# A change to a kernel

A Trainium2 kernel in Tile. Each change is traced through the code before it is run; then its result is given, and at the end why.

## The inputs

From the reference program:

~~~python
D_MODEL = 1024
BATCH = 1
SEQ = 1024
DEPTH = 2
N_MIXERS = 2
NORM_EPS = 1e-5
DILATED_GROUPS = ((128, 1), (512, 4), (2048, 16))
N_GROUPS = len(DILATED_GROUPS)
ATTN_HEADS = 8
HEAD_DIM = D_MODEL // ATTN_HEADS
ATTN_WIDTH = ATTN_HEADS * HEAD_DIM
ATTN_IN = N_GROUPS * 3 * ATTN_WIDTH
ATTN_BLOCK = 128
ROPE_THETA = 10000.0
GLA_HEADS = 4
GLA_KEY_DIM = D_MODEL // 2
GLA_VAL_DIM = D_MODEL
GLA_DK = GLA_KEY_DIM // GLA_HEADS
GLA_DV = GLA_VAL_DIM // GLA_HEADS
GLA_GATE_RANK = 16
GLA_GATE_NORMALIZER = 16.0
GLA_CHUNK = 64
GLA_IN = 2 * GLA_KEY_DIM + 2 * GLA_VAL_DIM + GLA_GATE_RANK
D_FF = 4 * D_MODEL
kernel_name = "hybrid_dilated_attn_gla_sqrelu"
_drawn_inputs = setup_inputs
def setup_inputs(seed: int = 0) -> dict:
    key = jax.random.key(seed)
    ks = jax.random.split(key, 16)
    n_attn = (DEPTH + 1) // N_MIXERS
    n_gla = DEPTH // N_MIXERS
    def w(k, shape, fan_in):
        return jax.random.normal(k, shape, jnp.float32) * (fan_in ** -0.5)
    def gain(k, shape):
        return 1.0 + 0.02 * jax.random.normal(k, shape, jnp.float32)
    return {
        "x": jax.random.normal(ks[0], (BATCH, SEQ, D_MODEL), jnp.float32),
        "norm_mix_w": gain(ks[1], (DEPTH, D_MODEL)),
        "norm_mlp_w": gain(ks[2], (DEPTH, D_MODEL)),
        "final_norm_w": gain(ks[3], (D_MODEL,)),
        "attn_w_in": w(ks[4], (n_attn, D_MODEL, ATTN_IN), D_MODEL),
        "attn_w_out": w(ks[5], (n_attn, ATTN_WIDTH, D_MODEL), ATTN_WIDTH),
        "gla_w_in": w(ks[6], (n_gla, D_MODEL, GLA_IN), D_MODEL),
        "gla_w_gate_up": w(ks[7], (n_gla, GLA_GATE_RANK, GLA_KEY_DIM), GLA_GATE_RANK),
        "gla_b_gate": 0.02 * jax.random.normal(ks[8], (n_gla, GLA_KEY_DIM), jnp.float32),
        "gla_norm_w": gain(ks[9], (n_gla, GLA_DV)),
        "gla_w_out": w(ks[10], (n_gla, GLA_VAL_DIM, D_MODEL), GLA_VAL_DIM),
        "mlp_w_up": w(ks[11], (DEPTH, D_MODEL, D_FF), D_MODEL),
        "mlp_w_down": w(ks[12], (DEPTH, D_FF, D_MODEL), D_FF),
    }
def setup_inputs(seed=0):
    import zlib
    import numpy as np
    out = dict(_drawn_inputs(seed))
    spreads = {}
    factors = {'norm_mix_w': 2.924,
     'final_norm_w': 9.054,
     'gla_b_gate': 8.0,
     'gla_norm_w': 20.291,
     'norm_mlp_w': 2.728}
    for name, (base, spread) in spreads.items():
        noise = np.random.default_rng([zlib.crc32(name.encode()), seed]).standard_normal(out[name].shape)
        drawn = base * np.exp(spread * noise) if base else spread * noise
        out[name] = __import__('jax').numpy.asarray(drawn.astype(out[name].dtype))
    for name, factor in factors.items():
        out[name] = (out[name] * factor).astype(out[name].dtype)
    return out
~~~

## The kernel

This version passes the check below. Parts that the changes do not touch are left out, as marked.

~~~python
import math
from collections import deque
from contextlib import ExitStack
import concourse.bass as bass
import concourse.tile as tile
from concourse import mybir
from concourse._compat import with_exitstack
F32 = mybir.dt.float32
F32R = mybir.dt.float32r
BF16 = mybir.dt.bfloat16
U32 = mybir.dt.uint32
AF = mybir.ActivationFunctionType
OP = mybir.AluOpType
# ... lines 14 to 16 left out
P = 128
D = 1024
S = 1024
NB = S // P
KT = D // P
HEADS = 8
HD = 128
AW = HEADS * HD
NG = 3
FF = 4096
EPS = 1e-5
GH = 4
DK = 128
DV = 256
RANK = 16
CH = 64
GNORM = 16.0
NEG = -1e30
RAW = 4
@with_exitstack
def hybrid_trunk(ctx, tc, x, norm_mix, norm_mlp, norm_fin, a_in, a_out, g_in, g_up, g_b, g_nw,
                 g_out, m_up, m_down, tab, msk, gmask, ident_d, out):
    nc = tc.nc
    pe, act, dve, pool, sp = nc.tensor, nc.scalar, nc.vector, nc.gpsimd, nc.sync
    cst = ctx.enter_context(tc.tile_pool(name="cst", bufs=1))
    wk = ctx.enter_context(tc.tile_pool(name="wk", bufs=1))
    psp = ctx.enter_context(tc.tile_pool(name="psp", bufs=8, space=PSUM))
    drp = ctx.enter_context(tc.tile_pool(name="drp", bufs=1, space=DRAM))
    ctx.enter_context(tc.manual_schedule())
    def h8(shape, dt, name):
        return wk.tile(shape, dt, name=name, tag="h8", bufs=12)
    def k4(shape, dt, name):
        return wk.tile(shape, dt, name=name, tag="k4", bufs=25)
    def t2(shape, dt, name):
        return wk.tile(shape, dt, name=name, tag="t2", bufs=8)
    def r6(shape, name):
        return wk.tile(shape, F32, name=name, tag="r6", bufs=1)
    def sm(shape, name):
        return wk.tile(shape, F32, name=name, tag="sm", bufs=19)
    def bank(name):
        return psp.tile([P, 512], F32, name=name, tag="ps", bufs=8)
# ... lines 58 to 61 left out
    def later(n, fn):
        timed.append((now[0] + n, fn))
# ... lines 64 to 70 left out
    def tick():
        now[0] += 1
        run_due()
        for _ in range(rate[0]):
            if steps:
                steps.popleft()()
        W.pump()
    def faster(n):
        rate[0] = n
    def settle():
        while timed:
            now[0] += 1
            run_due()
    def drain_steps():
        while steps:
# ... lines 86 to 88 left out
    class Weights:
        def __init__(self):
            self.slots = []
            self.scales = []
            self.ndma = 0
            self.nprep = 0
# ... lines 95 to 100 stand in the diff
        def add(self, src, scale=None):
            self.slots.append(src)
            self.scales.append(scale)
        def dma(self):
            n = self.ndma
            if n < len(self.slots):
                self.ndma += 1
                src = self.slots[n]
                self.raws[n] = k4([P] + list(src.shape[1:]), F32, "raw")
                sp.dma_start(self.raws[n], src)
        def prep(self, eng=pool):
            n = self.nprep
            while self.ndma <= n:
                self.dma()
            src, scale = self.raws.pop(n), self.scales[n]
            self.nprep += 1
            hi = k4(list(src.shape), F32R, "whi")
            lo = k4(list(src.shape), F32R, "wlo")
            if scale is None:
                act.activation(hi, src, AF.Copy)
                eng.tensor_tensor(lo, src, hi.bitcast(F32), op=OP.subtract)
            else:
                act.activation(hi, src, AF.Copy, scale=scale)
# ... lines 124 to 130 stand in the diff
                self.prep(dve)
            if n > 0:
                self.prep(self.second)
        def take(self, n):
            while self.nprep < self.used + n:
                self.prep(dve)
            got = [self.parts.pop(i) for i in range(self.used, self.used + n)]
# ... lines 138 to 141 left out
    W = Weights()
    def cols(w, c0, n, k0=0, nk=KT):
        return w.rearrange("(kt p) c -> p kt c", p=P)[:, k0:k0 + nk, c0:c0 + n]
    def add_rows(w, k0, scale=None):
        for k in range(2):
            W.add(w[P * (k0 + k):P * (k0 + k + 1), :], None if scale is None else scale[:, k:k + 1])
    a_in, a_out, g_in, g_out = a_in[0], a_out[0], g_in[0], g_out[0]
# ... lines 149 to 152 left out
        sp.dma_start(t, bass.AP(tensor=row.tensor, offset=row.offset, ap=[[0, P], [1, D]]))
        return t
    def mm3(ps, sh, sl, mh, ml, start, stop):
        pe.matmul(ps, sh, mh, start=start, stop=False)
        pe.matmul(ps, sh, ml, start=False, stop=False)
        pe.matmul(ps, sl, mh, start=False, stop=stop)
    def split(hi, lo, src, on_act=True):
# ... lines 160 to 163 left out
        dve.tensor_tensor(lo, src, hi.bitcast(F32), op=OP.subtract)
    def rstd_of(ss, n, scale):
# ... lines 166 to 168 left out
        dve.tensor_scalar(v, ss, scale, EPS, op0=OP.mult, op1=OP.add)
        act.activation(t, v, AF.Ln)
        act.activation(y, t, AF.Exp, scale=-0.5)
# ... lines 172 to 176 left out
    def row_rstd(rows):
        n = len(rows)
        ss = sm([P, n], "ss")
# ... lines 180 to 183 left out
    def norm_scale(rows, wbc, step=512, y=None):
# ... lines 185 to 192 left out
        ps = bank("pT").rearrange("p (k t) -> p k t", k=2)
# ... lines 194 to 198 left out
        def __init__(self, hi, lo):
            self.hi, self.lo = hi, lo
        @staticmethod
        def at(tiles, k):
            n = 4 // len(tiles)
            return tiles[k // n][:, k % n, :]
# ... lines 205 to 211 left out
    class Halves:
        def __init__(self, xs, wbc, up, spill):
            self.xs, self.wbc, self.up, self.spill = xs, wbc, up, spill
            self.xn, self.y = {}, {}
            one = lambda name, dt: [h8([P, 4, 512], dt, name)]
            self.one = one
            self.two = lambda name, dt: [k4([P, 2, 512], dt, name) for _ in range(2)]
            self.a = {}
        def rstd(self, p):
            self.y[p] = row_rstd([self.xs[p][:, 0, :], self.xs[p][:, 1, :]])
        def norm(self, p, step=512):
# ... lines 223 to 225 left out
        def turn(self, p, pairs=(0, 2, 1, 3)):
# ... lines 227 to 250 left out
        def cut(self, name, c):
            a = self.a
            src = {"a11": a.get((0, 0)), "a12": a.get((0, 1)), "a22": a.get((1, 1)),
                   "s1": getattr(self, "s1", None), "s2": getattr(self, "s2", None),
                   "s3": a.get((1, 0)), "s4": a.get((0, 1))}[name]
            self.split(name, src, c, self.one, self.two if name in ("s2", "s3", "s4") else self.one)
# ... lines 257 to 297 left out
        def finish(self):
# ... lines 299 to 359 left out
            up.load(4)
            up.product(2, P5)
            up.product(0, P3)
            up.fetch(3, "g", "d")
            up.product(1, P3)
            up.add(0, P3)
            up.squared(0, P3)
            up.sums(0)
        def finish_keys(self, low_rank):
            up, a = self.up, self.a
            P1, P2, P6, P5, P7, P4, P3 = range(7)
            def split(name, src, lo):
# ... lines 372 to 392 stand in the diff
            self.sum2(1)
            up.done(2, P1)
            go(2, P2)
            split("s2", self.s2, self.two)
# ... lines 397 to 437 stand in the diff
            up.done(2, P7)
            go(2, P4)
            up.add(2, P4)
            go(2, P3)
            up.add(2, P3)
            go(3, P6)
# ... lines 444 to 451 left out
    AHEAD = 4
    PARTS = ("ah", "al", "d", "gh", "gl", "bh", "bl")
    class Ahead:
        def __init__(self, take, raw, out):
            self.take, self.raw_tiles, self.out = take, raw, out
            self.todo = deque()
            self.behind = deque()
            for p in range(AHEAD):
                self.plan(p)
        def plan(self, p):
# ... lines 462 to 464 left out
            def load():
                r["x"] = self.raw_tiles()
                for k in range(2):
                    for c, src in self.take(p, k):
                        sp.dma_start(r["x"][k][:, :, c:c + src.shape[-1]], src)
# ... lines 470 to 476 left out
            def cut(hi, lo, src, *stored):
                act.activation(hi, src, AF.Copy)
                def rest():
                    dve.tensor_tensor(lo, src, hi.bitcast(F32), op=OP.subtract)
                    if stored:
                        put(*stored)
                self.behind.append(rest)
            def less(dst, a, b):
                dve.tensor_tensor(dst, a, b, op=OP.subtract)
            def one():
# ... lines 487 to 489 left out
            def two():
                pair("d")
                cut(o["d"][:, 0], o["d"][:, 1], block(1, 1), "d")
            def three():
                less(block(0, 0), block(0, 1), block(0, 0))
                less(block(0, 1), block(1, 1), block(0, 1))
                pair("bh", "bl")
                cut(o["bh"][:, 1], o["bl"][:, 1], block(0, 0))
            def four():
                less(block(1, 1), block(1, 1), block(0, 0))
                cut(o["bh"][:, 0], o["bl"][:, 0], block(1, 1), "bh", "bl")
            def five():
                less(block(1, 0), block(1, 0), block(1, 1))
                pair("gh", "gl")
                cut(o["gh"][:, 0], o["gl"][:, 0], block(0, 1))
            def six():
                cut(o["gh"][:, 1], o["gl"][:, 1], block(1, 0), "gh", "gl")
            self.todo.extend((load, one, two, three, four, five, six))
        def step(self):
            late = list(self.behind)
            self.behind.clear()
            for fn in late:
# ... lines 512 to 517 stand in the diff
        return [(DK * b, cols(g_in, 512 * b + DK * p, DK, 4 * k, 4)) for b in range(2)]
    def raw_k4():
        return [k4([P, 4, 256], F32, "praw") for _ in range(2)]
    NP = FF // 256
    ORDER = ("a12", "a11", "s1", "s2", "s4", "s3", "a22")
    KEEP = ("a11", "a12", "a22", "s1", "s2", "s3", "s4")
    class Up:
        OPERANDS = ("a11", "a12", "s2", "s1", "s3", "a22", "s4")
        flat = 3
        def __init__(self, i):
            self.w = m_up[i]
            self.ahead = wpre[i]
# ... lines 530 to 536 stand in the diff
                for k in range(2):
                    sp.dma_start(self.raw[p][k], cols(self.w, 256 * p, 256, 4 * k, 4))
        def fetch(self, p, *names):
            w = self.part.setdefault(p, {})
            for n in names:
                got = []
                for part in ("d",) if n == "d" else (n + "h", n + "l"):
                    t = self.two(F32R, "w" + part)
                    sp.dma_start(t.bitcast(F32), self.ahead[p][PARTS.index(part)]
                                 .rearrange("p (a b c) -> p a b c", a=2, b=4))
                    got.append(t)
                w[n] = got[0] if n == "d" else tuple(got)
        def cut(self, hi, lo, src):
            act.activation(hi, src, AF.Copy)
            self.remain(lambda: dve.tensor_tensor(lo, src, hi.bitcast(F32), op=OP.subtract))
        def remain(self, fn):
            fn()
        def two(self, dt, name):
            return k4([P, 2, 4, 128], dt, name)
        def stage(self, p, s):
            if p >= self.count:
                return
            if s != 5:
                r1, r2 = self.raw[p]
                b11, b12, b21, b22 = r1[:, :, :128], r1[:, :, 128:], r2[:, :, :128], r2[:, :, 128:]
# ... lines 562 to 593 left out
        def product(self, p, s, ks=range(4)):
# ... lines 595 to 645 left out
                dve.tensor_tensor(c, st["V"], st["e2"], op=OP.add)
# ... lines 647 to 657 left out
        def store(self, p, i, t):
            sp.dma_start(acts[p // 2][i:i + t.shape[1], p % 2].rearrange("i p c -> p i c"), t)
        def sums(self, p):
            st = self.st.pop(p)
            c11, c12, rb = st["c11"], st["c12"], st["rb"]
# ... lines 663 to 670 left out
        def run(self, tail):
# ... lines 672 to 677 left out
            self.sums(1)
            for p in range(3, NP):
                first = 2 if p == 3 else 0
                for s in range(first, 7):
                    self.product(p, s)
                    if s == first:
# ... lines 684 to 686 left out
                    if s == first + 1:
                        self.sums(p - 1)
                        self.load(p + 2)
                    if s > first and (p, s) != (3, 3):
                        self.done(p, s - 1)
# ... lines 692 to 698 stand in the diff
            self.h.clear()
        def end(self):
            self.done(NP - 1, 6)
            self.sums(NP - 1)
    act.preload_act_table_set("natural_log_exp_and_others")
    og = [drp.tile([S, NG, HD + 2], F32, name=f"og{h}") for h in range(HEADS)]
    oscr = drp.tile([S, D], F32, name="oscr")
    xscr = drp.tile([S, D], F32, name="xscr")
    xmid = drp.tile([S, D], F32, name="xmid")
    acts = [drp.tile([7, 2, P, 512], F32, name=f"acts{m}") for m in range(8)]
    vscr = drp.tile([S, NG, AW], F32, name="vscr")
    qks = [[drp.tile([P, 2, 512], F32, name=f"qks{h}_{i}") for i in range(2)] for h in range(GH)]
    gks = [drp.tile([P, 4, S], F32, name=f"gks{h}") for h in range(GH)]
    zscr, gscr, uscr = (drp.tile([S, D], F32, name=n) for n in ("zscr", "gscr", "uscr"))
    wpre = [[[drp.tile([P, 1024], F32, name=f"wp{i}_{p}_{n}") for n in PARTS] for p in range(AHEAD)] for i in range(3)]
    class Values:
        BLOCKS = ((1, 0), (0, 0), (0, 1), (1, 1), (1, 1), None, (1, 0))
        def __init__(self, w, first, put):
            self.w, self.first, self.put = w, first, put
            self.STEPS = 14 * len(first)
            self.h, self.raw, self.kept, self.cut, self.acc, self.c, self.t = {}, {}, {}, {}, {}, {}, {}
# ... lines 720 to 723 left out
        def load(self, n):
# ... lines 725 to 735 left out
        def prep(self, n):
            if n < self.STEPS:
                self.rounded(n)
                self.remain(n)
        def total(self, n):
# ... lines 741 to 766 left out
        def remain(self, n):
            hi, t = self.cut[n]
            lo = k4([P, 2, 512], F32R, "dl")
            dve.tensor_tensor(lo, t, hi.bitcast(F32), op=OP.subtract)
            self.cut[n] = hi, lo
        def product(self, n, blocks=range(4)):
# ... lines 773 to 777 left out
            th, tl = self.cut[n]
# ... lines 779 to 794 left out
        def add(self, name, s, t, g):
            c = self.c.pop((name, t))
            dve.tensor_tensor(c, self.acc[s][t], c, op=OP.add)
            half, quad = divmod({"c11": 0, "c12": 1, "c21": 2, "c22": 3}[name], 2)
            row = 512 * half + 128 * t
            sp.dma_start(self.put(g)[row:row + 128, 512 * quad:512 * quad + 512], c)
        def sums(self, n):
# ... lines 802 to 805 left out
            for t in (2 * m, 2 * m + 1):
                if q == 1:
                    self.copy("c11", "B", t)
                elif q == 2:
                    self.add("c11", "A", t, g)
                elif q == 3:
                    self.copy("c22", "B", t)
                elif q == 4:
                    self.copy("c12", "A", t)
                elif q == 5:
                    self.add("c12", "B", t, g)
                elif q == 6:
                    self.copy("c21", "A", t)
                    self.add("c22", "A", t, g)
        def step(self, n):
            self.sums(n)
# ... lines 822 to 827 stand in the diff
        agenda.setdefault(t, []).append((rank, fn))
    def advance():
        clock[0] += 1
        for _, fn in sorted(agenda.pop(clock[0], []), key=lambda e: e[0]):
            fn()
# ... lines 833 to 838 left out
    def load_values(g, h):
        v = k4([P, NB, HD], F32, "v")
# ... lines 841 to 850 left out
    scale = HD ** -0.5
    class Attention:
        def __init__(self, g, h, qT, kT):
            self.g, self.h, self.qT, self.kT, self.st = g, h, qT, kT, {}
        def scores(self, j):
            ps = bank("pS").rearrange("p (i k) -> p i k", i=2)
# ... lines 857 to 862 left out
        def soft(self, j):
            ps = self.st[j]
# ... lines 865 to 877 left out
        def turn(self, j):
            tile_, row = self.st[j]
            pt = tile_[:, 0, :].rearrange("p (i k) -> p i k", i=2)
            ps = bank("pP")
# ... lines 882 to 924 left out
        def __init__(self, h):
            self.h = h
            self.raw, self.part, self.t, self.st = {}, {}, {}, {}
            self.count = HEADS * NG
            self.w = a_in.rearrange("(kt p) (b c) -> p kt b c", p=P, c=AW)
            self.dst = {}
# ... lines 931 to 961 left out
        def remain(self, fn):
            if self.behind:
                at(clock[0] + 1, fn, 8)
            else:
                fn()
        behind = False
# ... lines 968 to 972 left out
                def fn():
                    e = t2([P, 512], F32, name)
                    act.activation(e, st[b], AF.Copy)
                    st[name] = e
# ... lines 977 to 1003 left out
            def begin():
                a.qT, a.kT = self.dst.pop((p, 0)), self.dst.pop((p, 1))
# ... lines 1006 to 1041 left out
        def load(half):
            rows[half] = merge_load(h, half)
        def start(half):
            part[half] = merge_weights(rows[half])
# ... lines 1046 to 1054 left out
        hi, lo = second(p // 2, kp)
# ... lines 1056 to 1059 left out
        hi, lo = second(half, kp)
        ps = bank("pT")
# ... lines 1062 to 1064 left out
    reached = set()
# ... lines 1066 to 1079 left out
        def load(half):
            rows[half] = merge_load(h, half)
# ... lines 1082 to 1086 left out
        for half in range(2):
# ... lines 1088 to 1185 left out
    ahead = Ahead(up_columns(0), raw_h8, wpre[0])
# ... lines 1187 to 1209 left out
        def __init__(self, o, src_x):
            self.o, self.n, self.src_x, self.loaded = o, 0, src_x, set()
            self.xs = [h8([P, 2, D], F32, "xs") for _ in range(4)]
            self.t = ([h8([P, 2, S], F32R, "oTh") for _ in range(2)], [h8([P, 2, S], F32R, "oTl") for _ in range(2)])
# ... lines 1214 to 1224 left out
    ol = []
# ... lines 1226 to 1244 left out
        while mark not in reached:
# ... lines 1246 to 1248 left out
    def tail():
        c = clock[0]
        heads.follow(heads.count - 1, c, ((6, 7, 8, 9), (9, 10, 11, 12), (11, 12, 13, 14)))
        load, start, finish = merges(HEADS - 1, merged)
        rows = {}
        for _ in range(3):
            advance()
        def early(half):
# ... lines 1257 to 1260 left out
        for i, (half, h) in enumerate(((0, 4), (0, 5), (0, 6), (1, 4), (1, 5), (1, 6))):
# ... lines 1262 to 1269 left out
    def out_proj(layer, wbc_row, o, up):
# ... lines 1271 to 1274 left out
        W.limit = 4
        W.second = pool if layer else dve
# ... lines 1277 to 1279 left out
        def add_block(tb, lhs, w, n, quiet=False):
            last = tb == NB - 1 and n == 1
            ps = bank("pd")
            for k in range(4):
                a, b = lhs(k)
                wh, wl = w[k]
                mm3(ps, a, b, wh[:, 512 * n:512 * n + 512], wl[:, 512 * n:512 * n + 512], k == 0, k == 3)
                if last:
                    W.free(1)
            xx = xs[tb // 2][:, tb % 2, 512 * n:512 * n + 512]
            dve.tensor_tensor(xx, ps, xx, op=OP.add)
            if quiet:
                W.pump()
            else:
                tick()
        for tb in range(NB):
# ... lines 1296 to 1303 stand in the diff
        W.second = pool
        W.limit = 5
        w = W.take(4)
        wbc = load_norm_w(wbc_row)
        st = Halves(xs, wbc, up, xmid)
        for tb in range(NB):
            if tb == 2:
                drain_to((layer, 1))
# ... lines 1312 to 1320 left out
    class Down:
        def __init__(self, i, next_norm, spill):
# ... lines 1323 to 1330 left out
        def fetch(self, n):
            if n < 56:
                q, m = divmod(n, 8)
                t = self.sin[n] = k4([P, 2, 512], F32, "sin")
                sp.dma_start(t, acts[m][KEEP.index(ORDER[q])].rearrange("j p c -> p j c"))
        def load(self, n):
# ... lines 1337 to 1350 left out
        def prep(self, n):
# ... lines 1352 to 1378 left out
        def product(self, n, blocks=range(4)):
# ... lines 1380 to 1391 left out
        def add(self, s, half, t, n):
            tb = 4 * half + t
            x = self.xs[tb // 2][:, tb % 2, 512 * n:512 * n + 512]
            dve.tensor_tensor(x, self.acc[s][t], x, op=OP.add)
# ... lines 1396 to 1503 left out
    gm, bgate, gnw = masks[:, 0:128].bitcast(U32), masks[:, 128:132], masks[:, 132:134]
# ... lines 1505 to 1516 left out
        up = low.pop("up")
# ... lines 1518 to 1535 left out
    class Keys(Up):
        def __init__(self):
            self.ahead, self.count = wpre[2], GH
            self.h = {}
            self.raw, self.part, self.t, self.st = {}, {}, {}, {}
# ... lines 1541 to 1559 left out
    up = Up(0)
# ... lines 1561 to 1565 left out
    def low_rank(half):
        ps = bank("pl")
        names = ("s1", "a22") if half else ("a11", "a12")
        for j, name in enumerate(names):
            w = low["wd"] if half and j else low["w"][:, 4 * j:4 * j + 4, :]
            for k in range(4):
                for n, t in enumerate(keys.h[name].parts(k)):
                    pe.matmul(ps[:96, :], w[:, k, :], t, start=j + k + n == 0, stop=j == 1 and k == 3 and n == 1)
        o = lrT[:, 512 * half:512 * half + 512]
        act.activation(o[:96], ps[:96, :], AF.Copy)
        dve.tensor_tensor(o[64:96], ps[64:96, :], o[64:96].bitcast(F32), op=OP.subtract)
    def logits(h, half):
        ps = bank("pg")
        pe.matmul(ps, gup[:, DK * h:DK * h + DK], lrT[:96, 512 * half:512 * half + 512], start=True, stop=True)
        return ps
    dec = [sm([P, 3, NB], "dec") for _ in range(GH)]
    class Gate:
        def __init__(self, h, half, z=None):
            self.h, self.half, self.z = h, half, z
            self.d = dec[h][:, :, 4 * half:4 * half + 4]
        def load(self):
            self.qk = k4([P, 2, 512], F32, "qk2")
            sp.dma_start(self.qk, qks[self.h][self.half])
# ... lines 1589 to 1596 stand in the diff
            act.activation(a, a, AF.Ln, bias=1.0)
            pool.tensor_tensor(m, m, a, op=OP.subtract)
        def views(self):
            ch = lambda t: t.rearrange("p (b c s) -> p c b s", c=2, s=CH)
            return [ch(t) for t in (self.eb[:, 0, :], self.eb[:, 1, :], self.es, self.a, self.m)]
        def exp(self, o, t, sign):
            act.activation(o, t, AF.Exp, scale=sign / GNORM)
        def second(self):
            self.eb = k4([P, 2, 512], F32, "eb")
            self.es = t2([P, 512], F32, "es")
            dve.tensor_tensor_scan(self.a, reset, self.m, 0.0, op0=OP.mult, op1=OP.add)
            e_q, e_k, e_s, a_c, m_c = self.views()
            end = [a_c[:, c, :, CH - 1:CH].to_broadcast([P, 4, CH]) for c in range(2)]
            pool.tensor_tensor(m_c[:, 0], a_c[:, 0], end[0], op=OP.subtract)
            pool.tensor_tensor(m_c[:, 1], end[1], a_c[:, 1], op=OP.subtract)
# ... lines 1612 to 1614 left out
        def third(self):
# ... lines 1616 to 1618 left out
            self.exp(e_s[:, 1], m_c[:, 1], 1.0)
            d = self.d
            dve.tensor_copy(d[:, 0, :], e_s[:, 0, :, CH - 1])
            dve.tensor_copy(d[:, 1, :], e_q[:, 1, :, CH - 1])
            dve.tensor_tensor(d[:, 2, :], d[:, 0, :], d[:, 1, :], op=OP.mult)
# ... lines 1624 to 1648 stand in the diff
        def load(self):
            self.z = k4([P, 2, 512], F32, "gz")
            sp.dma_start(self.z, self.at(zscr))
        def first(self):
            d = self.d = k4([P, 2, 512], F32, "gd")
            act.activation(d, self.z, AF.Exp, scale=-1.0)
            dve.tensor_scalar(d, d, 1.0, 3e38, op0=OP.add, op1=OP.min)
        def second(self):
            e = self.e = k4([P, 2, 512], F32, "ge")
            act.activation(e, self.d, AF.Ln)
            act.activation(e, e, AF.Exp, scale=-1.0)
        def third(self):
            z, d, e = self.z, self.d, self.e
# ... lines 1662 to 1721 stand in the diff
                for n in range(4):
                    b = 4 * j + n
                    pe.matmul(ps[:, n, :], self.k_m[i][:, b, :], self.q_m[i][:, b, :], start=True, stop=True)
                dve.copy_predicated(AM[i][:, 4 * j:4 * j + 4, :], gm[:, None, :].to_broadcast([P, 4, P]), ps)
        def turn(self, j):
            if j == 0:
                self.kd = [k4([P, NB, DK], F32, "kd") for _ in range(2)]
            for i in range(2):
                pk = bank("pk").rearrange("p (b d) -> p b d", d=DK)
                for n in range(4):
# ... lines 1732 to 1746 stand in the diff
                    dve.scalar_tensor_tensor(new, self.st[b, i], dec[self.h0 + i][:, 2, b:b + 1], ps[:, i, :],
                                             op0=OP.mult, op1=OP.add)
                self.st[b + 1, i] = new
        def output(self, b):
            po = bank("pO").rearrange("p (i d) -> p i d", i=2)
            ss = sm([P, 2], "gss")
            for i in range(2):
# ... lines 1754 to 1811 stand in the diff
        ol[p] = one.y.pop(p)
        turned.turn(p)
    def t_y(p):
# ... lines 1815 to 1849 stand in the diff
    up = Up(1)
    out_proj(1, norm_mlp[1], turned, up)
    mlp(1, up, norm_fin, None)
_INS = ["x", "norm_mix_w", "norm_mlp_w", "final_norm_w", "attn_w_in", "attn_w_out", "gla_w_in",
        "gla_w_gate_up", "gla_b_gate", "gla_norm_w", "gla_w_out", "mlp_w_up", "mlp_w_down"]
def _tables():
    import numpy as np
    inv = (10000.0 ** (-np.arange(0, HD, 2, dtype=np.float64) / HD)).astype(np.float32)
    ang = (np.arange(S, dtype=np.float32)[:, None] * inv[None, :]).astype(np.float32)
    cos, sin = np.cos(ang).T, np.sin(ang).T
    tab = np.empty((P, 2, S), np.float32)
# ... lines 1861 to 1872 left out
def kernel(**inputs):
# ... lines 1874 to 1881 left out
    for name, a in given:
        arrays[f"in_{name}_dram"] = a
        args.append(nc.dram_tensor(f"in_{name}_dram", a.shape, _mybir.dt.from_np(a.dtype), kind="ExternalInput").ap())
    args.append(nc.dram_tensor("out_0_dram", (1, S, D), F32, kind="ExternalOutput").ap())
# ... lines 1886 to 1889 left out
~~~

## The check

Each version is built for the chip and then run in the instruction-level simulator with its race detector on. The run must end, and the outputs must be finite and agree with the reference within bounds. A version can fail by a data race, a semaphore race, a deadlock, NaN or inf, wrong values, a read of memory that it has not written, or a refusal by the build. The simulator fills memory that was never written with NaN and refuses most reads of bytes that still belong to an earlier tile. Tile gives a tile its slot at its first write; tiles of one tag take their slots in the order in which the code first writes them, while other ready work may be reordered; a deadlock over slots is found when the kernel is built. The race detector takes semaphore waits and drains, with what follows from them, as order. Queue order serves between TensorE's matmuls and transposes, except in the row-tile case below; on another engine it does not order a compute instruction's write after an earlier compute instruction's read, whatever the distance. It also counts as data races, when nothing orders them, two engines on one PSUM bank and 32-partition quadrant, reads included; two matmuls from different row tiles of one tiling mode into one bank and quadrant; and two Pool instructions in which different Q7 cores both read or both write the same 16 partitions, the cores being counted from each operand's start partition. A wait on an engine's compute instruction covers its earlier compute instructions. Most reads of SBUF or PSUM bytes last written under another tensor's name are refused, padding included.

## Change 1, to the kernel above

~~~diff
--- before.py
+++ after.py
@@ -95,6 +95,7 @@
             self.used = 0
             self.freed = 0
             self.limit = 5
+            self.early = RAW
             self.second = pool
             self.parts = {}
             self.raws = {}
@@ -124,7 +125,7 @@
                 dve.scalar_tensor_tensor(lo, src, scale, hi.bitcast(F32), op0=OP.mult, op1=OP.subtract)
             self.parts[n] = (hi, lo)
         def pump(self):
-            while self.ndma < min(self.nprep + RAW, len(self.slots)):
+            while self.ndma < min(self.nprep + self.early, len(self.slots)):
                 self.dma()
             n = min(2, len(self.slots) - self.nprep, self.limit - self.nprep + self.freed)
             if n == 2:
@@ -372,21 +373,22 @@
                 for c in range(2):
                     self.split(name, src, c, self.one, lo)
             def go(p, s):
+                advance()
                 up.product(p, s)
-                advance()
+            up.fetch(0, "b")
             go(0, P1)
             self.turn(2)
             up.done(0, P1)
             self.sum1(0)
             self.sum2(0)
             go(0, P2)
-            up.fetch(0, "b")
+            up.fetch(1, "b")
             go(1, P1)
             up.done(1, P1)
             go(1, P2)
             up.add(0, P2)
             self.turn(3)
-            up.fetch(1, "b")
+            up.fetch(0, "g", "d")
             go(2, P1)
             up.add(1, P2)
             self.sum1(1)
@@ -397,41 +399,40 @@
             go(3, P1)
             up.done(3, P1)
             go(3, P2)
+            up.fetch(1, "g", "d")
             up.add(2, P2)
             low_rank(0)
             split("s1", self.s1, self.one)
             up.add(3, P2)
-            up.fetch(0, "g", "d")
             go(0, P6)
+            up.fetch(2, "b")
             self.sum3()
             go(0, P5)
             split("s3", a[1, 0], self.two)
             up.done(0, P6)
-            up.fetch(1, "g", "d")
             go(1, P6)
             split("a22", a[1, 1], self.one)
             up.done(1, P6)
-            up.fetch(2, "b")
             go(1, P5)
+            up.fetch(2, "g", "d")
             go(0, P7)
             up.done(0, P7)
             go(0, P4)
             self.sum4()
             up.add(0, P4)
-            up.fetch(2, "g", "d")
+            up.fetch(3, "b")
             low_rank(1)
             go(1, P7)
             up.done(1, P7)
             split("s4", a[0, 1], self.two)
-            up.fetch(3, "b")
             go(1, P4)
             up.add(1, P4)
             go(2, P6)
             up.done(2, P6)
+            up.fetch(3, "g", "d")
             go(2, P5)
             go(0, P3)
             up.add(0, P3)
-            up.fetch(3, "g", "d")
             go(1, P3)
             up.add(1, P3)
             go(2, P7)
@@ -512,6 +513,47 @@
                 fn()
             if self.todo:
                 self.todo.popleft()()
+    class Trickle:
+        def __init__(self, out):
+            self.out = out
+            self.todo, self.behind = deque(), deque()
+            for p in range(GH):
+                self.plan(p)
+        def plan(self, p):
+            r = {}
+            def load():
+                t = wk.tile([P, 3, 4, DK], F32, name="traw", tag="r6", bufs=1)
+                x = t2([P, 4, DK], F32, "traw1")
+                r.update(b11=t[:, 0], b12=t[:, 1], b22=t[:, 2], b21=x)
+                for n, (k, b) in (("b11", (0, 0)), ("b21", (1, 0)), ("b22", (1, 1)), ("b12", (0, 1))):
+                    sp.dma_start(r[n], cols(g_in, 512 * b + DK * p, DK, 4 * k, 4))
+            def cut(src, hi, lo, i, j):
+                h, l = t2([P, 4, DK], F32R, "th"), t2([P, 4, DK], F32R, "tl")
+                act.activation(h, r[src], AF.Copy)
+                def rest():
+                    dve.tensor_tensor(l, r[src], h.bitcast(F32), op=OP.subtract)
+                    for t, n, k in ((h, hi, i), (l, lo, j)):
+                        sp.dma_start(self.out[p][PARTS.index(n)][:, 512 * k:512 * k + 512]
+                                     .rearrange("p (a b) -> p a b", a=4), t.bitcast(F32))
+                self.behind.append(rest)
+            def less(a, b, c):
+                dve.tensor_tensor(r[a], r[b], r[c], op=OP.subtract)
+            def three():
+                less("b11", "b12", "b11")
+                less("b12", "b22", "b12")
+                cut("b11", "bh", "bl", 1, 1)
+            def four():
+                less("b22", "b22", "b11")
+                cut("b22", "bh", "bl", 0, 0)
+            def five():
+                less("b21", "b21", "b22")
+                cut("b12", "gh", "gl", 0, 0)
+            self.todo.extend((load, lambda: None,
+                              lambda: cut("b11", "ah", "al", 0, 0),
+                              lambda: cut("b21", "ah", "al", 1, 1),
+                              lambda: cut("b22", "d", "d", 0, 1),
+                              three, four, five, lambda: cut("b21", "gh", "gl", 1, 1)))
+        step = Ahead.step
     def up_columns(i):
         return lambda p, k: [(0, cols(m_up[i], 256 * p, 256, 4 * k, 4))]
     def key_columns(p, k):
@@ -530,7 +572,7 @@
             self.count = NP
             self.h = {}
             self.raw, self.part, self.t, self.st = {}, {}, {}, {}
-            self.side = Ahead(key_columns, raw_k4, wpre[2]) if i == 0 else None
+            self.side = Trickle(wpre[2]) if i == 0 else None
         def load(self, p):
             if p < NP:
                 self.raw[p] = [k4([P, 4, 256], F32, "raw") for _ in range(2)]
@@ -692,7 +734,7 @@
                     self.stage(p + 1, s)
                     if p == 3 and s < 4:
                         self.stage(p + 1, s - 2)
-                    if self.side is not None and 4 <= p < NP - 1 and s % 2:
+                    if self.side is not None and 4 <= p < NP - 1 and (p + s) % 2 == 0:
                         self.side.step()
                     if p == NP - 1:
                         tail(s)
@@ -822,6 +864,18 @@
             self.prep(n + 2)
             self.load(n + 5)
             self.product(n)
+        def paced(self, n, between, blocks=range(4)):
+            self.load(n + 5)
+            ahead = n + 2 < self.STEPS
+            if ahead and n + 2 not in self.t:
+                self.total(n + 2)
+            self.sums(n)
+            if ahead:
+                self.rounded(n + 2)
+            between()
+            if ahead:
+                self.remain(n + 2)
+            self.product(n, blocks)
     clock = [0]
     agenda = {}
     def at(t, fn, rank=5):
@@ -1296,8 +1350,9 @@
             if tb % 2 == 0 and not layer:
                 o.turn(tb // 2 + 1)
             load_x(tb + 2)
-            if tb == (NB - 4 if layer else 3):
+            if tb == (NB - 1 if layer else 3):
                 W.limit = 6
+                W.early = RAW
             for n in range(2):
                 add_block(tb, lambda k: tuple(t[k // 2][:, k % 2, 128 * tb:128 * tb + 128] for t in oT), w, n, layer == 0 and tb == NB - 1 and n == 1)
         drain_to((layer, 0))
@@ -1589,8 +1644,8 @@
         def first(self):
             z = logits(self.h, self.half) if self.z is None else self.z
             b = bgate[:, self.h:self.h + 1]
-            a = self.a = t2([P, 512], F32, "ga")
-            m = self.m = t2([P, 512], F32, "gmn")
+            am = k4([P, 2, 512], F32, "ga")
+            a, m = self.a, self.m = am[:, 0, :], am[:, 1, :]
             act.activation(a, z, AF.Abs, bias=b)
             dve.tensor_scalar(m, z, b, 0.0, op0=OP.add, op1=OP.min)
             act.activation(a, a, AF.Exp, scale=-1.0)
@@ -1624,25 +1679,25 @@
         def keys(self):
             bs = lambda t: t.rearrange("p (b s) -> p b s", s=P)
             d = [self.d[:, c, :].unsqueeze(2).to_broadcast([P, 4, CH]) for c in range(2)]
-            mm, sk = k4([P, 2, 512], F32, "qkm"), k4([P, 2, 512], F32, "qsk")
-            q, k, eq, ek, es = (bs(t) for t in (self.qk[:, 0, :], self.qk[:, 1, :], self.eb[:, 0, :], self.eb[:, 1, :],
-                                                self.es))
-            q_m, k_m, q_s, kd = (bs(t[:, i, :]) for t in (mm, sk) for i in range(2))
-            dve.scalar_tensor_tensor(q_m, q, DK ** -0.5, eq, op0=OP.mult, op1=OP.mult)
-            pool.tensor_tensor(q_s[:, :, CH:], q_m[:, :, CH:], d[0], op=OP.mult)
-            dve.tensor_tensor(k_m, k, ek, op=OP.mult)
+            q, k, q_m, k_m, es = (bs(t) for t in (self.qk[:, 0, :], self.qk[:, 1, :], self.eb[:, 0, :],
+                                                  self.eb[:, 1, :], self.es))
+            dve.scalar_tensor_tensor(q_m, q, DK ** -0.5, q_m, op0=OP.mult, op1=OP.mult)
+            dve.tensor_tensor(k_m, k, k_m, op=OP.mult)
+            dve.scalar_tensor_tensor(q[:, :, :CH], q[:, :, :CH], DK ** -0.5, es[:, :, :CH], op0=OP.mult, op1=OP.mult)
+            dve.tensor_tensor(k[:, :, CH:], k[:, :, CH:], es[:, :, CH:], op=OP.mult)
+            dve.tensor_tensor(q[:, :, CH:], q_m[:, :, CH:], d[0], op=OP.mult)
+            dve.tensor_tensor(k[:, :, :CH], k_m[:, :, :CH], d[1], op=OP.mult)
+        def store(self):
             to = gks[self.h][:, :, 512 * self.half:512 * self.half + 512]
-            sp.dma_start(to[:, 0:2, :], mm)
-            dve.scalar_tensor_tensor(q_s[:, :, :CH], q[:, :, :CH], DK ** -0.5, es[:, :, :CH], op0=OP.mult, op1=OP.mult)
-            dve.tensor_tensor(kd[:, :, CH:], k[:, :, CH:], es[:, :, CH:], op=OP.mult)
-            dve.tensor_tensor(kd[:, :, :CH], k_m[:, :, :CH], d[1], op=OP.mult)
-            sp.dma_start(to[:, 2:4, :], sk)
+            sp.dma_start(to[:, 0:2, :], self.eb)
+            sp.dma_start(to[:, 2:4, :], self.qk)
         def plan(self, t, gap):
             at(t, self.first, 7)
             at(t + gap, self.second, 7)
             at(t + gap, self.load, 8)
             at(t + 2 * gap, self.third, 7)
             at(t + 3 * gap - (gap > 1), self.keys, 8)
+            at(t + 3 * gap - (gap > 1) + 1, self.store, 9)
     class Silu:
         def __init__(self, i, q):
             self.at = lambda t: t[256 * i:256 * i + 256, 512 * q:512 * q + 512].rearrange("(b p) c -> p b c", p=P)
@@ -1662,60 +1717,61 @@
             dve.tensor_tensor(d, d, e, op=OP.mult)
             dve.scalar_tensor_tensor(e, d, 2.0, e, op0=OP.subtract, op1=OP.mult)
             dve.scalar_tensor_tensor(e, z, -1.0, e, op0=OP.mult, op1=OP.mult)
-            sp.dma_start(self.at(gscr), e)
+        def store(self):
+            sp.dma_start(self.at(gscr), self.e)
         def plan(self, t):
-            for n, (fn, rank) in enumerate(((self.load, 9), (self.first, 8), (self.second, 8), (self.third, 8))):
-                at(t + n + (n > 0), fn, rank)
-    gates = Values(g_in, [2048, 1024], lambda g: (zscr, uscr)[g])
+            for n, fn in ((0, self.load), (2, self.first), (3, self.second), (3, self.third), (4, self.store)):
+                at(t + n, fn, 8)
+    class Gates(Values):
+        V = {}
+        def add(self, name, s, t, g):
+            if g == 0:
+                return Values.add(self, name, s, t, g)
+            c = self.c.pop((name, t))
+            half, quad = divmod({"c11": 0, "c12": 1, "c21": 2, "c22": 3}[name], 2)
+            if (quad, half) not in self.V:
+                self.V[quad, half] = h8([P, 4, 512], F32, "V")
+            dve.tensor_tensor(self.V[quad, half][:, t, :], self.acc[s][t], c, op=OP.add)
+    gates = Gates(g_in, [2048, 1024], lambda g: zscr)
     gates.h = keys.h
     c = clock[0]
-    zg = {}
-    def early_logits(h, half):
-        if h not in zg:
-            zg[h] = k4([P, S], F32, "zg")
-        act.activation(zg[h][:, 512 * half:512 * half + 512], logits(h, half), AF.Copy)
-    def late_gate(h, half, t):
-        def fn():
-            Gate(h, half, zg[h][:, 512 * half:512 * half + 512]).plan(t, 1)
-        at(t - 1, fn)
     for n, (h, half) in enumerate(((0, 1), (1, 1), (0, 0), (1, 0))):
-        Gate(h, half).plan(c + 15 + 3 * n, 2)
-    for n, (h, half) in enumerate(((2, 1), (3, 1), (2, 0), (3, 0))):
-        at(c + 25 + n // 2, lambda h=h, half=half: early_logits(h, half), 9)
-        late_gate(h, half, c + 30 + 2 * n)
+        Gate(h, half).plan(c + 16 + 3 * n, 2)
     for n in range(5):
-        at(c + 17 + n, lambda n=n: gates.load(n), 9)
-    at(c + 22, lambda: gates.prep(0), 9)
-    at(c + 25, lambda: gates.prep(1), 9)
+        at(c + 18 + n, lambda n=n: gates.load(n), 9)
+    at(c + 23, lambda: gates.prep(0), 9)
+    at(c + 26, lambda: gates.prep(1), 9)
     halves.finish_keys(low_rank)
-    c = clock[0]
-    for n, (i, q) in enumerate(((0, 0), (1, 0), (0, 1), (2, 0), (3, 0), (1, 1), (2, 1), (3, 1))):
-        Silu(i, q).plan(c + (7, 9, 13, 15, 17, 19, 21, 23)[n])
-    AM = [k4([P, NB, P], F32, "AM") for _ in range(2)]
+    c = clock[0] + 1
+    for t, h, half in ((0, 2, 1), (2, 3, 1), (3, 2, 0), (10, 3, 0)):
+        Gate(h, half).plan(c + t, 1)
+    for t, i, q in ((7, 0, 0), (9, 1, 0), (13, 0, 1), (15, 2, 0), (17, 3, 0), (19, 1, 1), (21, 2, 1), (23, 3, 1)):
+        Silu(i, q).plan(c + t)
+    AM = []
     class Pair:
         def __init__(self, h0):
             self.h0 = h0
-            self.st = {}
-            self.y = {}
-            self.Sb = [None, None]
-        def load_keys(self):
-            self.q_m, self.k_m, self.q_s, self.kT = [[k4([P, NB, P], F32, n) for _ in range(2)]
-                                                     for n in ("q_m", "k_m", "q_s", "kT")]
-            for i, ts in ((0, self.k_m), (1, self.q_m)):
-                for j in range(2):
-                    sp.dma_start(ts[j], gks[self.h0 + j][:, 1 - i, :].rearrange("p (b s) -> p b s", s=P))
-            for i, ts in ((3, self.kT), (2, self.q_s)):
+            self.st, self.y, self.G, self.open = {}, {}, {}, None
+        def load_keys(self, names, make):
+            for n in names:
+                ts = make("q" + n)
+                setattr(self, n, ts)
+                i = ("q_m", "k_m", "q_s", "kT").index(n)
                 for j in range(2):
                     sp.dma_start(ts[j], gks[self.h0 + j][:, i, :].rearrange("p (b s) -> p b s", s=P))
-        def wide(self, name, src, half):
-            ts = getattr(self, name, None)
-            if ts is None:
-                ts = [h8([P, NB, DV], F32, name) for _ in range(2)]
-                setattr(self, name, ts)
-            for j in range(2):
-                c = DV * (self.h0 + j)
-                sp.dma_start(ts[j][:, 4 * half:4 * half + 4, :],
-                             src[512 * half:512 * half + 512, c:c + DV].rearrange("(b p) c -> p b c", p=P))
+        @staticmethod
+        def apart(name):
+            return [k4([P, NB, P], F32, name) for _ in range(2)]
+        @staticmethod
+        def joined(name):
+            t = h8([P, 2, NB, P], F32, name)
+            return [t[:, j] for j in range(2)]
+        def load_gates(self, half):
+            t = self.G[half] = h8([P, 4, 512], F32, "G")
+            c = DV * self.h0
+            sp.dma_start(t, gscr[512 * half:512 * half + 512, c:c + 512].rearrange("(b p) c -> p b c", p=P))
+        def v(self, i, b):
+            return gates.V[self.h0 // 2, b // 4][:, b % 4, DV * i:DV * i + DV]
         def scores(self, j):
             for i in range(2):
                 ps = bank("pA").rearrange("p (b c) -> p b c", c=P)
@@ -1732,15 +1788,15 @@
                     pe.transpose(pk[:, n, :], self.kT[i][:, 4 * j + n, :], ident)
                 act.activation(self.kd[i][:, 4 * j:4 * j + 4, :], pk, AF.Copy)
         def update(self, b):
-            if b == NB - 1:
+            if b >= NB - 1:
                 return
             ps = bank("pU").rearrange("p (i d) -> p i d", i=2)
             for i in range(2):
-                pe.matmul(ps[:, i, :], self.kd[i][:, b, :], self.V[i][:, b, :], start=True, stop=True)
-            if b % 4 == 0:
-                self.Sb = [k4([P, 4, DV], F32, "Sb") for _ in range(2)]
+                pe.matmul(ps[:, i, :], self.kd[i][:, b, :], self.v(i, b), start=True, stop=True)
+            if b == 0:
+                self.Sb = k4([P, 2, 2, DV], F32, "Sb")
             for i in range(2):
-                new = self.Sb[i][:, b % 4, :]
+                new = self.Sb[:, i, b % 2, :]
                 if b == 0:
                     act.activation(new, ps[:, i, :], AF.Copy)
                 else:
@@ -1754,58 +1810,79 @@
                 if b:
                     pe.matmul(po[:, i, :], self.q_s[i][:, b, :], self.st.pop((b, i)), start=True, stop=False,
                               skip_group_check=True)
-                pe.matmul(po[:, i, :], AM[i][:, b, :], self.V[i][:, b, :], start=b == 0, stop=True,
-                          skip_group_check=True)
+                pe.matmul(po[:, i, :], AM[i][:, b, :], self.v(i, b), start=b == 0, stop=True, skip_group_check=True)
                 junk = t2([P, DV], F32, "gj")
                 act.activation(junk, po[:, i, :], AF.Square, accum_out=ss[:, i:i + 1])
+            return po, ss
+        def root(self, ss):
+            v, y, t = (sm([P, 2], n) for n in "vyt")
+            dve.tensor_scalar(v, ss, 1.0 / DV, EPS, op0=OP.mult, op1=OP.add)
+            act.activation(t, v, AF.Ln)
+            act.activation(y, t, AF.Exp, scale=-0.5)
+            return v, y, t
+        def flush(self):
+            if self.open is None:
+                return
+            b, po, (v, r, t) = self.open
+            self.open = None
+            dve.tensor_tensor(t, r, r, op=OP.mult)
+            dve.tensor_tensor(t, t, v, op=OP.mult)
+            dve.tensor_scalar(t, t, -0.5, 1.5, op0=OP.mult, op1=OP.add)
+            dve.tensor_tensor(r, r, t, op=OP.mult)
             if b % 2 == 0:
                 self.y[b // 2] = k4([P, 2, 2 * DV], F32, "gy")
-            y = self.y[b // 2]
-            def scaled():
-                r = rstd_of(ss, 2, 1.0 / DV)
-                for i in range(2):
-                    dve.scalar_tensor_tensor(y[:, b % 2, DV * i:DV * i + DV], po[:, i, :], r[:, i:i + 1],
-                                             self.G[i][:, b, :], op0=OP.mult, op1=OP.mult)
-            later(1, scaled)
-        def start(self):
-            self.scores(0)
-            self.turn(0)
-            self.scores(1)
-            self.update(0)
-            self.turn(1)
+            for i in range(2):
+                dve.scalar_tensor_tensor(self.y[b // 2][:, b % 2, DV * i:DV * i + DV], po[:, i, :], r[:, i:i + 1],
+                                         self.G[b // 4][:, b % 4, DV * i:DV * i + DV], op0=OP.mult, op1=OP.mult)
         def step(self, b):
-            self.output(b)
-            self.update(b + 1) if b + 1 < NB else None
+            po, ss = self.output(b)
+            self.update(b + 1)
+            self.flush()
+            self.open = b, po, self.root(ss)
     one, two = Pair(0), Pair(2)
-    for n in range(gates.STEPS):
-        if n == 14:
-            for k in range(0, KT, 2):
-                add_rows(g_out, k, gnw)
-        if n == 20:
-            for t in AM:
-                pool.memset(t, 0.0)
-        if n == 23:
-            one.wide("G", gscr, 0)
-        if n == 24:
-            one.wide("G", gscr, 1)
-        if n == 25:
-            one.wide("V", uscr, 0)
-        if n == 26:
-            one.load_keys()
-        gates.step(n)
-        advance()
-    for t in range(4):
-        gates.add("c21", "B", t, 1)
+    def clear_scores():
+        for _ in range(2):
+            t = k4([P, NB, P], F32, "AM")
+            pool.memset(t, 0.0)
+            AM.append(t)
+    def out_weights():
+        for k in range(0, KT, 2):
+            add_rows(g_out, k, gnw)
+    def begin():
+        one.update(0)
+        one.step(0)
+    for t, fn in ((19, lambda: one.load_keys(("k_m", "q_m", "kT"), Pair.joined)),
+                  (20, lambda: one.load_keys(("q_s",), Pair.apart)),
+                  (20, clear_scores),
+                  (22, lambda: one.load_gates(0)),
+                  (23, lambda: one.load_gates(1)),
+                  (23, out_weights),
+                  (24, lambda: (W.dma(), W.dma())),
+                  (25, lambda: (W.dma(), W.dma())),
+                  (24, lambda: one.scores(0)),
+                  (25, lambda: (one.turn(0), one.scores(1))),
+                  (26, lambda: one.turn(1)),
+                  (27, begin)):
+        at(c + t, fn, 9)
+    for n in range(gates.STEPS - 1):
+        gates.paced(n, advance)
+    W.second = dve
+    W.limit = 4
+    W.early = 0
+    W.prep(dve)
+    last = gates.STEPS - 1
+    for p in range(2):
+        blocks = [2 * p, 2 * p + 1]
+        if p == 0:
+            gates.paced(last, advance, blocks)
+        else:
+            gates.product(last, blocks)
+        for t in blocks:
+            gates.add("c21", "B", t, 1)
+        one.step(p + 1)
+        W.prep(dve)
     keys.h.clear()
-    one.wide("V", uscr, 1)
-    ol = []
-    W.second = dve
-    W.limit = 2
-    one.start()
-    tick()
-    for b in range(3):
-        one.step(b)
-        tick()
+    W.prep(dve)
     ol = [None] * 4
     turned = Turned(ol, xscr)
     def turn(p):
@@ -1815,35 +1892,28 @@
         t = two.y.pop(p)
         for kp in range(2):
             t_half1(p, kp, [t[:, i, DV * kp:DV * kp + DV] for i in range(2)])
-    def loads():
-        two.load_keys()
-        for half in range(2):
-            two.wide("V", uscr, half)
-        for half in range(2):
-            two.wide("G", gscr, half)
     turn(0)
+    one.step(3)
     none = lambda: None
     steps.extend([
-        lambda: one.step(3),
         lambda: one.step(4),
-        lambda: turn(1),
-        lambda: one.step(5),
+        lambda: (turn(1), one.step(5)),
         lambda: one.step(6),
-        lambda: (turn(2), one.step(7)),
-        loads,
-        none,
+        lambda: (turn(2), one.step(7), two.load_keys(("k_m", "q_m"), Pair.apart)),
+        lambda: (one.flush(), two.load_keys(("kT", "q_s"), Pair.apart), two.load_gates(0)),
+        lambda: two.load_gates(1),
         lambda: turn(3),
-        two.start,
+        lambda: (two.scores(0), two.turn(0)),
+        lambda: (two.scores(1), two.turn(1), two.update(0)),
         lambda: two.step(0),
         lambda: two.step(1),
         lambda: two.step(2),
         lambda: two.step(3),
-        lambda: (two.step(4), t_y(0)),
-        lambda: (two.step(5), t_y(1)),
-        lambda: reached.add((1, 0)),
-        lambda: two.step(6),
+        lambda: (t_y(0), two.step(4)),
+        lambda: two.step(5),
+        lambda: (t_y(1), two.step(6), reached.add((1, 0))),
         lambda: two.step(7),
-        lambda: t_y(2),
+        lambda: (two.flush(), t_y(2)),
         none,
         lambda: (t_y(3), reached.add((1, 1))),
     ])
~~~

### Trace

**Step 1. Hunks in order.**
- `Weights`: new field `early`, used by `pump` instead of `RAW` (k4 raws).
- `finish_keys`: `advance()` moves in front of `up.product`; the `up.fetch` calls move (k4).
- `Trickle`: new feeder of `wpre[2]`, with one r6 tile and several t2 tiles; its step condition changes.
- `Values.paced`: `step` reordered, with `between()` inside.
- `out_proj`: the `W.limit = 6` point for layer 1, plus `W.early = RAW`.
- `Gate`: a and m in one k4 tile; `keys` works in place; `store` is separate.
- `Silu`: separate `store`. `Gates`: value outputs stay in h8 tiles `V`.
- `Pair`: h8 keys and gates, a two-place state ring `Sb`, deferred `flush`; a new agenda and step list.

**Step 2. Does `pump` starve or overrun?** `out_weights` adds 8 slots at c+23. Four `W.dma()` follow, then four `W.prep(dve)`: one before the p loop, two in it, one after. With `W.early = 0`, `self.nprep + 0` issues no DMA ahead. `W.limit = 4` with 4 prepared and none freed gives n = 0. At tb = 7 of layer 1 `W.early = RAW` returns. `prep` also loads for itself through `while self.ndma <= n`. Starvation is excluded.

**Step 3. Trickle arithmetic.** `Ahead` cuts block(1,1) into d; then 00 = 01-00, 01 = 11-01, 11 = 11-00, 10 = 10-11. `less("b11","b12","b11")`, `less("b12","b22","b12")`, `less("b22","b22","b11")`, `less("b21","b21","b22")` are the same. Targets agree: bh[1] from b11, bh[0] from b22, gh[0] from b12, gh[1] from b21; d takes hi at 0 and lo at 1. The lines that fill ah/al in `Ahead` are left out, but 0 and 1 for b11 and b21 follow the gh/bh layout.

Can a `less` overwrite a block before its remainder is taken? `step` runs `late` first, then `todo`. The b22 cut for d is in entry 5, and its rest runs at the start of entry 6 (`three`); b22 changes in entry 7. The b21 cut is in entry 4 and b21 changes in entry 8. Order is kept.

**Step 4. Are there enough Trickle steps?** There are 4 × 9 = 36 entries, and the last rest needs a 37th call. For p = 4..14, even p gives s = 0, 2, 4, 6 (six times 4 = 24) and odd p gives s = 1, 3, 5 (five times 3 = 15). That is 39 calls, so all of `wpre[2]` is written before the keys fetch it.

Slots: the r6 tile of plan p+1 is written in `load`, after the last rest of plan p in that same call, so its one slot frees from earlier code. t2 pieces are [P,4,128] fp32, 2 KiB, like the others. Other r6 and t2 holders during `run` are left out.

**Step 5. Fetch moves.** Compared call by call, (0,b), (1,b), (2,b), (3,b) and every (p,g,d) come at or before their old place, so no product precedes its fetch. The k4 peak is higher for a while, but Gate drops from qk, eb, mm, sk to qk, eb, am. The exact k4 total cannot be formed, because the frees in `product` are left out.

**Step 6. Agenda times: can an entry fall in the past or never fire?** finish_keys makes 28 `go` calls, seven products for four p. Old entries at t ran after product t; new ones at t+1 run before product t+1, the same place or slightly later. First Gate: c+16, after `low_rank(1)`, which follows go 14 (0,P4). Its load at c+18 follows add(0,P4). Gate (0,0) loads at c+24, after add(0,P3) at go 19. The fourth Gate stores at c+31, run in the gates loop.

New c = clock+1, so `paced(n)` advances to c+n. Gates at c+0, 2, 3, 10 are ahead of the clock. The last advance, in `paced(27)`, reaches c+27, where `begin` and the last Silu store fire; rank 8 goes before 9.

**Step 7. zscr and gscr reads.** Silu loads at c+7, 9, 13, ... formerly ran after step 6, 8, 12; now they run after `sums(7)`, `sums(9)`, so later. Stores are at t+4: rows 0–511 of columns 0–511 by c+13, rows 512–1023 by c+21. `load_gates(0)` at c+22 and `load_gates(1)` at c+23 follow them. The second pair reads after c+27. No unwritten read appears.

**Step 8. Gate in-place math.** `q_m = q*scale*eq` overwrites eb[0] only after `third` took d from it. Then q's first half takes es, its second half `q_m*d[0]`; k's second half takes es, its first half `k_m*d[1]`. gks gets q_m, k_m, q_s, kd, and `load_keys` indexes in that order. Each in-place operand matches its output exactly, so the overlap warning for partial overlap does not apply.

**Step 9. V tiles.** `divmod` gives (half, quad); key `(quad, half)`, read as `(h0 // 2, b // 4)` with `b % 4` and DV*i: the same place as the former row and column of uscr. `begin` at c+27 reads only V[0,0], from c11, added in q = 2. `V[0,1]` blocks 0, 1 are added before `step(1)`, and 2, 3 before `step(2)`; b = 4 is first read at update(4) in step(3).

The product of the last step is split into blocks [0,1] and [2,3]; `th, tl = self.cut[n]` does not pop there. Its further lines are left out.

**Step 10. PSUM banks.** The `sums` pattern suggests A held from q = 1 to 6 and B renewed at q = 0, 2 and 6, so q = 2 to 4 is full. Scores come at c+24 and c+25, q = 5, after `sums` released two and then four B banks. At n = 26, A gives two more: turn(1) and product fit. At n = 27 `sums` releases the rest before `begin`. The gates at n = 2, 3, 10 are in q = 1 and 5; n = 0 comes before A exists. Open po adds one bank. Evacuations precede in code; no slot cycle shows.

**Step 11. h8, 12 slots.** New tiles: V[0,0] at 18, three joined at 19, G at 22 and 23, V[1,0] at 24, V[1,1] at 26, V[0,1] at the end: nine, while key operands retire per q. Joined tiles die after turn(1). Later, V[1,*] 2, G 2, turned 4 and xs 4 make exactly 12, and V[0,*] and the first G die in earlier code. A wait there is satisfiable.

**Step 12. Sb ring.** State b+1 lies at b%2. update(b) overwrites state b-1, last read by output(b-1), and `step(b-1)` calls output before update(b). st[b] is still present, since output(b) pops it later. The ring holds.

**Step 13. Flush and turns.** `root` plus `flush` is rsqrt with one Newton step: t = r·r·v, 1.5-0.5t. y[0] is complete after step(2), before turn(0); y[1] after step(4), before turn(1); y[2] after step(6); y[3] at `one.flush()`. For two, t_y(1) follows step(5) and t_y(3) follows `two.flush()`. Even at one list entry per tick, turn(1) falls in tb 0 and turn(3) in tb 3, before use.

**Step 14. Weighing.** No printed line yields a fault. The riskiest new access is the Sb ring rewrite, closed by `po, ss = self.output(b)` before `self.update(b + 1)`. What remains is a slot cycle in k4, t2 or r6 through unseen holders. A pass is expected.

Verdict before the run: it passes the check (chance of passing: 77 in 100).

### Result

The version passed the check. It also gave the right result on a Trainium2 chip.

## Why change 1 passed

A near version deadlocked:

~~~text
DeadlockException: Deadlock detected!
Tile gmn_14856 (needed by I-14858, InstTensorScalarPtr from kernel.py::1650) is waiting for a slot of tag 't2' of pool 'wk' (bufs=8); all of that tag's slots are held by c11_14783, c11_14785, c11_14839, c11_14841, es_14739, es_14846, ga_14855, gmn_14798.
Tile pB_14928 (needed by I-14938, InstMatmult from kernel.py::826) is waiting for a slot of tag 'ps' of pool 'psp' (bufs=8); all of that tag's slots are held by pA_14808, pA_14809, pA_14810, pA_14811, pB_14925, pB_14926, pB_14927, pg_14853.
If the tiles on a line above must be live at the same time, raise bufs= for their tag or give some of them another tag.
[cut]
~~~

From that version to this one:

~~~diff
--- before.py
+++ after.py
@@ -1645,6 +1645,6 @@
             z = logits(self.h, self.half) if self.z is None else self.z
             b = bgate[:, self.h:self.h + 1]
-            a = self.a = t2([P, 512], F32, "ga")
-            m = self.m = t2([P, 512], F32, "gmn")
+            am = k4([P, 2, 512], F32, "ga")
+            a, m = self.a, self.m = am[:, 0, :], am[:, 1, :]
             act.activation(a, z, AF.Abs, bias=b)
             dve.tensor_scalar(m, z, b, 0.0, op0=OP.add, op1=OP.min)
~~~

The tightest place is a Gate that starts inside the gates loop. The near version, in which the two `t2` tiles stand instead of `am`, stopped there while building.

Its message gives the `t2` tag's eight holders: four `c11`, two `es`, one `ga`, one `gmn`. The new Gate's `gmn` is the ninth tile and waits. The Gate has already put its logits into `pg_14853`, and the waiting `dve.tensor_scalar(m, z, b, ...)` is what must still read that bank. So `pg` stays held beside four `pA` and three `pB`, and a later product finds no bank for `pB_14928`. The `c11` tiles are given up only by `self.add("c11", "A", t, g)`, whose `dve` instructions come after that `dve.tensor_scalar`. Likely one `es` also waits for `keys`, which has rank 8 behind `first` at rank 7. The message does not name the heads: likely the Gate planned at c+3 is the one stuck.

`am = k4([P, 2, 512], F32, "ga")` keeps `a` and `m` out of `t2`. Of those nine tiles only four `c11` and two `es` remain there, six of eight; `m` gets written, `pg` is released and the products go on. The rule, that a tile waits while all `bufs` slots of its tag are held, comes from the message and the code.

The trace in hindsight. The pass was expected, but the trace did not reach the risk the near version shows. Step 10 closed PSUM with "no slot cycle shows" by counting banks alone; it did not ask whether the reader that releases `pg` could get its own tile. Step 5 used the `am` change only for the `k4` total, and step 14 left `t2` open. The result settles that doubt, with `k4` and `r6`. Steps 3, 4, 5, 9 and 10 rested partly on left-out lines: the layout of `ah`/`al`, other `t2` holders, frees in `product`, and the bank pattern. The message's four `pA`, three `pB` and a fourth `pB` wanted agree with that pattern. Step 6's link of the first Gate's load to add(0,P4) also rests on unprinted lines.

To carry over. When work that reads a PSUM bank is scheduled into a loop that nearly fills the banks, count the slots of the tag its output needs as well: a reader without a slot keeps its bank, and the tiles filling that tag may be freed only by work queued behind that reader.
